# A change to a kernel

A Trainium2 kernel in raw Bass. Each change is traced through the code before it is run; then its result is given, and at the end why.

## The inputs

From the reference program:

~~~python
D_MODEL = 1024
BATCH = 1
SEQ = 2048
DEPTH = 1
DEC_BATCH = 1
DEC_SEQ = 32
PAST_LEN = 2048
CHUNK = 64
CONV_DIM = D_MODEL // 2
CONV_W = 3
N_HEADS = 8
HEAD_DIM = 64
ATT_DIM = N_HEADS * HEAD_DIM
QBLOCK = 128
FORGET_BIAS = 2.0
LN_EPS = 1e-5
ALPHA = (2.0 * DEPTH) ** 0.25
BETA = (8.0 * DEPTH) ** -0.25
IN_COLS = 4 * CONV_DIM + 3 * ATT_DIM + N_HEADS + ATT_DIM + 2 * D_MODEL
kernel_name = "hybrid_shortconv_fox_stream_step"
_drawn_inputs = setup_inputs
def setup_inputs(seed: int = 0) -> dict:
    key = jax.random.key(seed)
    ks = jax.random.split(key, 18)
    n = jax.random.normal
    f32 = jnp.float32
    return {
        "x_prompt": n(ks[0], (BATCH, SEQ, D_MODEL), f32),
        "x_sample": n(ks[1], (DEC_BATCH, DEC_SEQ, D_MODEL), f32),
        "cache_k": n(ks[2], (DEPTH, DEC_BATCH, PAST_LEN, N_HEADS, HEAD_DIM), f32),
        "cache_v": n(ks[3], (DEPTH, DEC_BATCH, PAST_LEN, N_HEADS, HEAD_DIM), f32),
        "cache_logf": jax.nn.log_sigmoid(FORGET_BIAS + n(ks[4], (DEPTH, DEC_BATCH, PAST_LEN, N_HEADS), f32)),
        "state_conv": n(ks[5], (DEPTH, DEC_BATCH, CONV_W - 1, CONV_DIM), f32),
        "ln_in_g": 1.0 + 0.02 * n(ks[6], (D_MODEL,), f32),
        "ln_in_b": 0.02 * n(ks[7], (D_MODEL,), f32),
        "w_in": n(ks[8], (DEPTH, D_MODEL, IN_COLS), f32) * D_MODEL ** -0.5,
        "b_f": FORGET_BIAS + 0.1 * n(ks[9], (DEPTH, N_HEADS), f32),
        "conv_w": n(ks[10], (DEPTH, CONV_W, CONV_DIM), f32) * CONV_W ** -0.5,
        "w_proj_a": n(ks[11], (DEPTH, CONV_DIM, D_MODEL), f32) * (CONV_DIM ** -0.5 * BETA),
        "w_proj_b": n(ks[12], (DEPTH, ATT_DIM, D_MODEL), f32) * (ATT_DIM ** -0.5 * BETA),
        "w_out": n(ks[13], (DEPTH, D_MODEL, D_MODEL), f32) * (D_MODEL ** -0.5 * BETA),
        "ln_g": 1.0 + 0.02 * n(ks[14], (DEPTH, D_MODEL), f32),
        "ln_b": 0.02 * n(ks[15], (DEPTH, D_MODEL), f32),
    }
def setup_inputs(seed=0):
    import zlib
    import numpy as np
    out = dict(_drawn_inputs(seed))
    spreads = {}
    factors = {'cache_k': 6.839,
     'cache_v': 5.028,
     'cache_logf': 8.0,
     'state_conv': 4.178,
     'ln_g': 2.875,
     'ln_b': 2.865}
    for name, (base, spread) in spreads.items():
        noise = np.random.default_rng([zlib.crc32(name.encode()), seed]).standard_normal(out[name].shape)
        drawn = base * np.exp(spread * noise) if base else spread * noise
        out[name] = __import__('jax').numpy.asarray(drawn.astype(out[name].dtype))
    for name, factor in factors.items():
        out[name] = (out[name] * factor).astype(out[name].dtype)
    return out
~~~

## The kernel

This version passes the check below. Parts that the changes do not touch are left out, as marked.

~~~python
from contextlib import ExitStack
import concourse.bass as bass
from concourse import mybir
F32 = mybir.dt.float32
F32R = mybir.dt.float32r
BF16 = mybir.dt.bfloat16
ALU = mybir.AluOpType
ACT = mybir.ActivationFunctionType
AX_X = mybir.AxisListType.X
P = 128
D = 1024
KT = D // P
SEQ = 2048
DEC = 32
PAST = 2048
T = SEQ + DEC
CH = 416
NCH = T // CH
SUB = CH // 4
TAIL = SEQ - (NCH - 1) * CH
H = 8
HD = 64
ATT = H * HD
CONV = 512
CW = 3
NB = SEQ // P
QW = 512
NQ = SEQ // QW
# ... lines 29 to 35 left out
NG = 3
HK = KT // 2
KINDS = [x for j in range(4) for x in (("A1", j), ("KV", j), ("A2", j), ("QZ", j), ("G", 2 * j), ("G", 2 * j + 1))]
PER = len(KINDS)
NSETS = NG * PER
NPRO = 7
# ... lines 42 to 50 left out
PLAIN = ((0, 0), (2, 2), (6, 0), (5, 2), (0, 5), (2, 6), (6, 5), (5, 6))
HIGH_X = (0, 1, 2, 3, 4, 5, 6)
def build(nc, x_prompt, x_sample, cache_k, cache_v, cache_logf, state_conv, ln_in, w_tiles, w_f, b_f,
# ... lines 54 to 66 left out
        vh=dram("v_hi", (T, ATT)), vl=dram("v_lo", (T, ATT)),
# ... lines 68 to 73 left out
    g_out = [nc.alloc_semaphore(name=f"g_out{i}") for i in range(2)]
    lead = lead_tensors(nc)
# ... lines 76 to 81 left out
def tools(nc, ctx, held, tag):
    def sb(name, shape, dt=F32):
        return ctx.enter_context(nc.sbuf_tensor(f"{tag}_{name}", shape, dt))
    def pb(name, shape=(P, 512), dt=F32):
        return ctx.enter_context(nc.psum_tensor(f"{tag}_{name}", list(shape), dt))
    def sem(name):
        held.append(nc.alloc_semaphore(name=f"{tag}_{name}"))
        return held[-1]
# ... lines 90 to 94 left out
    def __call__(self, name, shape, at, dt=F32):
# ... lines 96 to 99 left out
    sb, me = Place(nc, "at"), Stage()
    me.main = sb("main", [P, 2, 4, SEQ], 0, F32R)
    me.km = [sb(f"km{i}", [HD + 4, SEQ], (20480, 43072)[i], F32R) for i in range(2)]
    me.qm = [sb(f"qm{i}", [HD + 4, SEQ], (22528, 45120)[i], F32R) for i in range(2)]
    me.max_in1, me.main_in, me.v_in, me.rows_in = (
        nc.alloc_semaphore(name=f"at_{x}") for x in ("max_in1", "lead_main_in", "lead_v_in", "lead_rows_in"))
# ... lines 106 to 131 left out
    at = LEAD_PER * (i - LEAD_AT)
# ... lines 133 to 135 left out
    at, u = {}, 0
# ... lines 137 to 141 left out
        for what, before in (("k", 2), ("v", 1)):
# ... lines 143 to 159 left out
def front(nc, held, s, g_out, lead, x_prompt, x_sample, ln_in, w_tiles, w_f, b_f, conv_w, cache_logf, state_conv, ident, causal,
          k_prompt, v_prompt, logf_prompt, conv_prompt, k_sample, v_sample, logf_sample, conv_sample):
    with ExitStack() as ctx:
        _, pb, sem = tools(nc, ctx, held, "fr")
        sb = Place(nc, "fr")
# ... lines 165 to 185 left out
        ones = sb("one", [H, 8], 53072)
# ... lines 187 to 194 left out
        v0 = [lead.main[:, 0, 2 + x].rearrange("p (b c) -> p b c", c=P) for x in range(2)]
# ... lines 196 to 222 left out
        w_lo = [sem(f"w_lo{k}") for k in range(NPRO)]
# ... lines 224 to 237 left out
        lead_in, lead_ones, lead_consts = sem("lead_in"), sem("lead_ones"), sem("lead_consts")
# ... lines 239 to 254 left out
        def done(i, idx):
            before, i = len(PLAIN), i - 1
# ... lines 257 to 298 left out
        def _(sp):
            def load_x(n):
                at = GT * (n // NBLK) + P * (n % NBLK)
                rows, q = norm_rows(n), x_in[n % NBLK]
                if n >= NBLK:
                    before = n - NBLK if n < NBLK + 3 else n - 3
# ... lines 305 to 344 left out
            def split_out(i, n, hi, lo):
                tok, w = tokens(i)
                sp.wait_ge(ol_done, n + 1)
                for to, of in ((hi, oh), (lo, ol)):
                    sp.dma_start(s[to][channels(i), tok], of[:, n % 2, 0:w].bitcast(F32)).then_inc(oh_out[n % 2], 16)
            def rows_out(i, what, to, to_sample):
                sp.wait_ge(t_read, uses[what, i, 1] + 1)
# ... lines 352 to 359 left out
            def v_split_out(i, n):
# ... lines 361 to 364 left out
                for to, of in (("vh", oh), ("vl", ol)):
                    src = of[:, n % 2, :].bitcast(F32).rearrange("p (a c) -> p a c", a=NBLK)
# ... lines 367 to 370 left out
            def load_lead():
                sp.wait_ge(x_lo, x_before(NG))
                sp.wait_ge(ol_done, 4 * 9 + 2)
                for to, of in ((km0, s["kh"]), (qm0, s["qh"])):
                    sp.dma_start(to[0:HD, :].bitcast(F32), of[0:HD, 0:SEQ]).then_inc(lead_in, 16)
                sp.wait_ge(ck_out, 32 * NG)
                sp.wait_ge(lead_ones, 2)
# ... lines 378 to 380 left out
                sp.dma_start(mask[:, :], causal).then_inc(lead_in, 16)
            def load_lead_main(n):
                sp.wait_ge(*ck_all)
# ... lines 384 to 402 stand in the diff
                    sp.dma_start(to.bitcast(F32), of).then_inc(lead.max_in1, 16)
            load_x(0)
# ... lines 405 to 421 left out
            for i in range(NSETS + 2):
# ... lines 423 to 478 left out
                if i % PER == 4 and i < NSETS:
                    sp.wait_ge(flo_done, g + 1)
                    n = GT if g < NG - 1 else LAST_PROMPT
                    for x, of in enumerate((fz, fe)):
                        sp.dma_start(s["ck"][x, :, g * GT:g * GT + n], of[:, 0:n]).then_inc(ck_out, 16)
# ... lines 484 to 496 left out
                if n is not None:
# ... lines 498 to 500 left out
                if i == 2 * PER + 14:
                    sp.wait_ge(past_lo, 2)
                    for x, of in enumerate(past_h):
                        at = SEQ + x * PAST // 2
                        sp.dma_start(s["ck"][0, :, at:at + PAST // 2], of[:, :]).then_inc(ck_out, 16)
                    sp.dma_start(s["ck"][1, :, SEQ:SEQ + PAST], past_c[:, :]).then_inc(ck_out, 16)
                    for x, of in enumerate((fz, fe)):
                        sp.dma_start(s["ck"][x, :, SEQ + PAST:CKW], of[:, LAST_PROMPT:LAST_VALID]).then_inc(ck_out, 16)
                if i == 2 * PER + 10:
                    load_lead()
                if 2 * PER + 15 <= i < 2 * PER + 19:
# ... lines 512 to 519 stand in the diff
            sp.wait_ge(oh_out[1], 96 * 4 * NG)
            sp.wait_ge(rb_out, rb_total(8 * NG))
            sp.wait_ge(zb_out, 16 * 4 * NG)
# ... lines 523 to 963 left out
        def _(dve):
# ... lines 965 to 1138 left out
            for i in range(1, NSETS + 2):
# ... lines 1140 to 1271 left out
                if i == 2 * PER + 11:
                    dve.wait_ge(past_sum, 4)
                    tail = slice(LAST_PROMPT, LAST_VALID)
                    dve.tensor_tensor_scan(fcum[:, tail], ones[:, 0:1].broadcast_to([H, DEC]), flf[:, tail], past_c[:, PAST - 1:PAST],
                                           ALU.mult, ALU.add).then_inc(summed, 1)
                if i == 2 * PER + 13:
                    dve.wait_ge(summed, NG + 1)
                    for half in range(2):
                        dve.wait_ge(past_hi, half + 1)
                        at = slice(half * PAST // 2, (half + 1) * PAST // 2)
                        dve.scalar_tensor_tensor(out=past_c[:, at].bitcast(F32R), in0=past_c[:, at], scalar=-8.0,
                                                 in1=past_h[half][:, :], op0=ALU.mult, op1=ALU.subtract)
                    dve.wait_ge(fhi_done, NG + 1)
                    tail = slice(LAST_PROMPT, LAST_VALID)
                    dve.scalar_tensor_tensor(out=fe[:, tail].bitcast(F32R), in0=fcum[:, tail], scalar=-8.0, in1=fz[:, tail],
                                             op0=ALU.mult, op1=ALU.subtract).then_inc(past_lo, 2)
        @block.gpsimd
        def _(pool):
# ... lines 1290 to 1298 left out
            pool.wait_ge(x_lo, x_before(NG))
            for t in (km0, qm0):
                pool.memset(t[HD:HD + 4, :].bitcast(F32), 1.0).then_inc(lead_ones, 1)
# ... lines 1302 to 1312 stand in the diff
            for idx in (0, 2, 5):
                pool.wait_ge(w_lo[idx], NSETS)
            pool.memset(qm1[HD:HD + 4, :].bitcast(F32), 1.0).then_inc(lead_ones, 1)
def project(pe, out, parts):
    for i, (w_hi, w_lo, x_hi, x_lo) in enumerate(parts):
        pe.matmul(out, w_hi, x_hi, start=(i == 0), stop=False)
        pe.matmul(out, w_hi, x_lo, start=False, stop=False)
        last = pe.matmul(out, w_lo, x_hi, start=False, stop=(i == len(parts) - 1))
    return last
def rest(nc, held, s, g_out, lead, cache_k, cache_v, causal, blocks, wpa_tiles, wpb_tiles, w_out, ln_in, ln_out, y_prompt, y_sample):
    with ExitStack() as ctx:
        att = prompt_attention(nc, held, s, g_out, lead, causal)
        sam = sample_attention(nc, held, s, att, cache_k, cache_v, blocks)
        mrg = merge(nc, held, s, g_out, att, sam, wpa_tiles, wpb_tiles)
# ... lines 1327 to 1355 left out
def prompt_attention(nc, held, s, g_out, lead, causal):
    st_ = Stage()
    with ExitStack() as ctx:
        _, pb, sem = tools(nc, ctx, held, "at")
        sb = Place(nc, "at")
        HR = HD + 4
        main = lead.main
        km = lead.km + [sb("km2", [HR, SEQ], 16384, F32R)]
        qm = lead.qm + [sb("qm2", [HR, SEQ], 26624, F32R)]
        RING = 4
        wide_mask = sb("wide_mask", [P, QW], 28672)
        p_hi = sb("p_hi", [P, RING, QW], 30720, F32R)
        p_lo = sb("p_lo", [P, RING, QW], 32768, F32R)
        zb = sb("zb", [HD, 2, SEQ], 34880)
        y = sb("y", [HD + 1, 2, SEQ], 38976)
        rcp_all = sb("rcp_all", [HD, SEQ], 18432)
        y_hi = sb("y_hi", [HD, NQ, QW], 24576, F32R)
        y_lo = sb("y_lo", [HD, NQ, QW], 47168, F32R)
        mask = sb("mask", [P, P], 49344)
        eye, eye_b, mask_b = lead.eye, lead.eye_b, lead.mask_b
        piece_max, row_max, neg_max, neg_rows = lead.piece_max, lead.row_max, lead.neg_max, lead.neg_rows
# ... lines 1377 to 1383 stand in the diff
        const_in, ones_set = sem("const_in"), sem("ones_set")
        main_in = [sem(f"main_in{i}") for i in range(2)]
        max_in = [sem("max_in0"), lead.max_in1, sem("max_in2")]
        m_in = [sem(f"m_in{i}") for i in range(3)]
        s_done = sem("s_done")
        p_done = sem("p_done")
        lo_done = sem("lo_done")
        pv_done = sem("pv_done")
        unit_done = sem("unit_done")
# ... lines 1393 to 1401 stand in the diff
        y_out = [sem(f"y_out{i}") for i in range(NQ)]
        steps = [(q, kb) for q in range(NQ) for kb in range(4 * q + 4)]
        NS = len(steps)
        ends = [steps.index((q, 4 * q + 3)) for q in range(NQ)]
        units = [(i, c) for i in range(NB) for c in range(i // 4 + 1)]
        NU = len(units)
# ... lines 1408 to 1417 stand in the diff
        st_.rows_done = rows_done
        st_.all_p, st_.all_pv, st_.all_read = (lo_done, NS * H + RING), (pv_done, NS * H + RING), (o_read, NQ * H + 2)
        st_.head6_done = pv_done, NS * (H - 1) + RING
        st_.scaled, st_.gated = (y_scaled, NQ * H), (y_gated, NQ * H)
        st_.highs, st_.lows = (yh_done, NQ * H), (yl_done, NQ * H)
        st_.head6_lows = yl_done, NQ * (H - 1)
# ... lines 1424 to 1429 left out
        def y_store(sp, h, q):
            sp.wait_ge(yl_done, NQ * h + q + 1)
            for to, of in ((s["ybh"], y_hi), (s["ybl"], y_lo)):
# ... lines 1433 to 1450 stand in the diff
            def load_max(h):
                rows, m = slice(h * HD, (h + 1) * HD), h % 3
                for to, of in ((km[m][0:HD], s["kh"][rows, 0:SEQ]), (qm[m][0:HD], s["qh"][rows, 0:SEQ]),
                               (km[m][HD:HD + 2], s["ck"][:, h:h + 1, 0:SEQ].rearrange("a h t -> a (h t)"))):
                    sp.dma_start(to.bitcast(F32), of).then_inc(max_in[m], 16)
            def load_main(h):
                rows, b = slice(h * HD, (h + 1) * HD), h % 2
# ... lines 1458 to 1478 stand in the diff
                        sp.wait_ge(ones_set, 2)
                    load_max(h + 2)
                if h == 1:
# ... lines 1482 to 1499 stand in the diff
                d = max(0, kb - 4 * q)
                keys, cols = slice(kb * P, (kb + 1) * P), slice(d * P, QW)
                asked = slice(q * QW + d * P, (q + 1) * QW)
                if st == 0:
                    if h == 0:
# ... lines 1505 to 1511 stand in the diff
                pe.wait_ge(lo_done, NS * h + st + 1)
                bank = s_bank[st % RING]
                diagonal = kb >= 4 * q
                pe.matmul(bank[:, cols], ks[:, b, keys], qs[:, b, asked], start=True, stop=False)
                last = pe.matmul(bank[:, cols], km[h % 3][:, keys], qm[h % 3][:, asked], start=False, stop=not diagonal)
# ... lines 1517 to 1519 left out
            def values(h, b, st):
                q, kb = steps[st]
                d = max(0, kb - 4 * q)
# ... lines 1523 to 1537 stand in the diff
                width = end - c * QW
                if u == 0:
                    pe.wait_ge(max_in[h % 3], 48 * (h // 3 + (1 if h % 3 else 0)))
# ... lines 1541 to 1545 left out
                pe.matmul(bank[:, 0:width], qm[h % 3][0:HD + 2, i * P:(i + 1) * P], km[h % 3][0:HD + 2, c * QW:end],
# ... lines 1547 to 1550 left out
            def head(h, b, more=True, ahead=True):
                for st in range(NS):
                    if st + LEAD < NS:
                        scores(h, b, st + LEAD)
                    elif ahead:
                        scores(h + 1, 1 - b, st + LEAD - NS)
                    if more:
                        for u in step_units(st):
                            unit(h + 1, 1 - b, u, m_bank[u % 2])
# ... lines 1560 to 1570 stand in the diff
                act.wait_ge(y_out[q], 32 * h)
            act.activation(y_hi[:, q, :], y[0:HD, b, q * QW:(q + 1) * QW], ACT.Copy).then_inc(yh_done, 1)
        st_.upper = upper
        def scalar(act):
            act.sem_inc(lo_done, RING)
            act.sem_inc(pv_done, RING)
            act.sem_inc(unit_read, 2)
            act.sem_inc(o_read, 2)
            def probs(h, st):
                q, kb = steps[st]
                cols = slice(max(0, kb - 4 * q) * P, QW)
# ... lines 1582 to 1589 stand in the diff
                    act.wait_ge(m_in[(h - 1) % 3], used(h - 1, 3, 32))
                act.activation(neg_rows[:, :], m_bank[0][0:2 * NB, 0:P], ACT.Copy).then_inc(rows_done, 1)
            for h in range(H):
                for st in range(NS):
# ... lines 1594 to 1606 stand in the diff
                q, kb = steps[st]
                cols = slice(max(0, kb - 4 * q) * P, QW)
                r = st % RING
                dve.wait_ge(p_done, NS * h + st + 1)
                dve.tensor_tensor(p_lo[:, r, cols], s_bank[r][:, cols], p_hi[:, r, cols].bitcast(F32), ALU.subtract)\
                   .then_inc(lo_done, 1)
            def unit(h, u, bank):
                i, c = units[u]
                width = min((c + 1) * QW, (i + 1) * P) - c * QW
# ... lines 1616 to 1619 left out
                else:
                    dve.tensor_tensor_reduce(out=bank[:, 0:width], in0=bank[:, 0:width], in1=wide_mask[:, QW - width:QW],
                                             scale=1.0, scalar=-3e38, op0=ALU.add, op1=ALU.max,
                                             accum_out=piece_max[:, i, c:c + 1]).then_inc(unit_read, 1)
            def whole_max(h):
# ... lines 1625 to 1629 left out
                dve.tensor_scalar(neg_max[:, 0:NB], row_max[:, :], -1.0, None, ALU.mult).then_inc(maxed, 1)
                dve.wait_ge(maxed, 2 * h)
                dve.scalar_tensor_tensor(out=neg_max[:, NB:2 * NB], in0=row_max[:, :], scalar=-1.0,
# ... lines 1633 to 1642 stand in the diff
                        low(h, st + 1)
                    elif more or not b:
                        low(h + 1, 0)
                    if more:
                        for u in step_units(st):
# ... lines 1648 to 1661 stand in the diff
            dve.wait_ge(mask_made, 2)
            low(0, 0)
            for h in range(H):
                if h == 1:
# ... lines 1666 to 1674 stand in the diff
        def gate(pool, h, b, q):
            pool.wait_ge(y_scaled, NQ * h + q + 1)
            at = y[0:HD, b, q * QW:(q + 1) * QW]
            pool.tensor_tensor(at, at, zb[:, b, q * QW:(q + 1) * QW], ALU.mult).then_inc(y_gated, 1)
        def lower(pool, h, b, q):
            pool.wait_ge(yh_done, NQ * h + q + 1)
            pool.tensor_tensor(y_lo[:, q, :], y[0:HD, b, q * QW:(q + 1) * QW], y_hi[:, q, :].bitcast(F32),
# ... lines 1682 to 1701 stand in the diff
    me = Stage()
    with ExitStack() as ctx:
        _, pb, sem = tools(nc, ctx, held, "sa")
        sb = Place(nc, "sa")
# ... lines 1706 to 1708 left out
        HQ = H * DEC
# ... lines 1710 to 1714 left out
        ND = NB // 2
        k_rows = sb("k_rows", [P, NP, 4, ATT], 0)
        v_rows = sb("v_rows", [P, ND, 2, ATT], 0)
        v_hi = sb("v_hi", [P, NB, ATT], 8192, F32R)
# ... lines 1719 to 1721 left out
        p_hi = sb("p_hi", [P, 2, 2 * HQ], 18432, F32R)
        p_lo = sb("p_lo", [P, 2, 2 * HQ], 19456, F32R)
# ... lines 1724 to 1729 left out
        v_lo = sb("v_lo", [P, NB, ATT], 34880, F32R)
# ... lines 1731 to 1740 left out
        row_max, shift, sums, rcp = (small[:, 10 + 2 * i:12 + 2 * i] for i in range(4))
        last_t = [pb(f"t{i}") for i in (2, 3)]
        s_bank = [pb(f"s{i}") for i in range(2)]
        o_bank = [pb(f"o{i}") for i in range(2)]
# ... lines 1745 to 1749 left out
        v_in = [sem(f"v_in{i}") for i in range(ND)]
# ... lines 1751 to 1755 left out
        p_turned, ph_done, pl_done, pv_done, summed, rcp_done = (
            sem("p_turned"), sem("ph"), sem("pl"), sem("pv"), sem("summed"), sem("rcp"))
        rows_done, y_turned, y_done, yh_done, yl_done = (
            sem("rows"), sem("y_turned"), sem("y"), sem("yh"), sem("yl"))
# ... lines 1760 to 1826 left out
        def scalar(act, mrg):
# ... lines 1828 to 1837 left out
            def upper(n):
                rows, cols = turned_part(n)
                act.wait_ge(p_turned, n + 1)
                if n >= 2:
                    act.wait_ge(pv_done, n - 1)
                act.activation(p_hi[0:rows, n % 2, 0:cols], t_bank[n % 4][0:rows, 0:cols], ACT.Copy)\
                   .then_inc(ph_done, 1)
# ... lines 1845 to 1886 left out
            act.activation(y_hi[:, :, :], y[:, :, :], ACT.Copy).then_inc(yh_done, 1)
        def vector(dve, mrg):
# ... lines 1889 to 1894 left out
            def lower(n):
                rows, cols = turned_part(n)
                dve.wait_ge(ph_done, n + 1)
                dve.tensor_tensor(p_lo[0:rows, n % 2, 0:cols], t_bank[n % 4][0:rows, 0:cols],
                                  p_hi[0:rows, n % 2, 0:cols].bitcast(F32), ALU.subtract).then_inc(pl_done, 1)
            dve.wait_ge(pick_in, 16)
            dve.tensor_copy(pick[:, :], pick32[:, :]).then_inc(picked, 1)
            for c in range(NP):
                for t in range(4 * c, 4 * c + 4):
                    dve.wait_ge(k_hi_done, t + 1)
                    at = slice((t % 4) * P, (t % 4 + 1) * P)
# ... lines 1906 to 1912 stand in the diff
            low_v(dve, 4, v_lo_own)
            max_scores(NP - 1)
# ... lines 1915 to 1918 left out
            dve.tensor_scalar(shift, row_max, -SCALE, None, ALU.mult).then_inc(shifted, 1)
            low_v(dve, 5, v_lo_own)
            for n in range(NT):
                lower(n)
                if n == 1:
                    dve.wait_ge(*att.gated)
                    low_v(dve, 2, v_lo_own)
                    low_v(dve, 3, v_lo_own)
                if n in (4, 5):
                    dve.wait_ge(*att.lows)
# ... lines 1929 to 1931 left out
                if n >= NT - 3 and n < NT - 1:
                    g = n - (NT - 3)
                    dve.wait_ge(exped, 2 * NP + 2)
                    dve.tensor_reduce(sums[:, g:g + 1], probs[:, g, :], AX_X, ALU.add).then_inc(summed, 1)
            mrg.low_w(dve, 0, 1)
            dve.wait_ge(summed, 2)
            dve.reciprocal(rcp, sums).then_inc(rcp_done, 1)
            dve.wait_ge(rcp_done, 1)
            dve.wait_ge(pv_done, NT)
# ... lines 1941 to 1947 left out
            for i in range(2):
                rows = slice(i * HD, (i + 1) * HD)
                for a in range(2):
                    own = slice((2 * a + i) * DEC, (2 * a + i + 1) * DEC)
                    o = s_bank[0][rows, :].rearrange("p (g a c) -> p g a c", g=2, a=2)[:, :, a, own]
                    pair = y[rows, :, :].rearrange("p (g a) q -> p g a q", a=2)[:, :, a, :]
                    gate = zb[rows, :, :].rearrange("p (g a) q -> p g a q", a=2)[:, :, a, :]
# ... lines 1955 to 1958 left out
        def tensor(pe, mrg):
            def scores(c):
# ... lines 1961 to 1965 left out
                for g in range(2):
# ... lines 1967 to 1971 left out
                    for a in (2 * g, 2 * g + 1):
                        own = slice(a * HQ + g * P, a * HQ + (g + 1) * P)
# ... lines 1974 to 1991 left out
            def values(n):
# ... lines 1993 to 2000 left out
                for kb in range(2 * n, min(2 * n + 2, NK)):
                    for g in range(2):
                        own = slice((kb % 2) * HQ + g * P, (kb % 2) * HQ + (g + 1) * P)
# ... lines 2004 to 2046 left out
def merge(nc, held, s, g_out, att, sam, wpa_tiles, wpb_tiles):
    me = Stage()
    with ExitStack() as ctx:
        _, pb, sem = tools(nc, ctx, held, "mg")
        sb = Place(nc, "mg")
        YT = CONV // P
        UNIT = YT * CH
        names = ("yah", "yal", "ybh", "ybl")
        at = {(0, "yah"): 22528, (0, "yal"): 44096, (0, "ybh"): 45760, (0, "ybl"): 47424}
# ... lines 2056 to 2060 left out
        w_lo = [sb(f"w_lo{i}", [P, 2 * YT, P], (28672, 21504, 19456, 50896)[i], F32R) for i in range(4)]
        gates = [sb(f"gates{i}", [P, 2, CH], (16384, 17216, 14976, 51920)[i]) for i in range(4)]
        part = sb("part", [P, 2, 2, CH], 42368)
# ... lines 2064 to 2071 left out
        gated, added = sem("gated"), sem("added")
        NT = D // P // 4
        IT = 4 * NCH
        items = [(n, b) for n in range(NCH) for b in range(4)]
# ... lines 2076 to 2079 left out
        me.gated, me.added = gated, added
# ... lines 2081 to 2092 left out
        def load_gates(sp, t, n, b):
# ... lines 2094 to 2096 left out
            own = slice((4 * t + b) * P, (4 * t + b + 1) * P)
# ... lines 2098 to 2108 left out
        me.load_w, me.load_y, me.load_gates, me.step, me.items, me.names = load_w, load_y, load_gates, step, items, names
# ... lines 2110 to 2181 left out
def output_norm(nc, held, s, mrg, w_out, ln_in, ln_out, y_prompt, y_sample):
    me = Stage()
    with ExitStack() as ctx:
        _, pb, sem = tools(nc, ctx, held, "ln")
        sb = Place(nc, "ln")
        N = NB + 1
        w_hi = [sb(f"w_hi{k}", [P, D], 44096 if k == 0 else 46144 if k == 1 else (k - 2) * 2 * D, F32R) for k in range(KT)]
        w_lo = [sb(f"w_lo{k}", [P, D], 45120 if k == 0 else 22528 if k == 1 else (k - 2) * 2 * D + D, F32R) for k in range(KT)]
# ... lines 2190 to 2282 left out
        def tensor(pe):
            pe.wait_ge(w_lo_done, KT)
            for t in range(N):
# ... lines 2286 to 2291 left out
                for half in range(2):
                    cols = slice(half * 512, (half + 1) * 512)
# ... lines 2294 to 2316 left out
        def vector(dve):
# ... lines 2318 to 2332 left out
            def norm(t, pieces):
# ... lines 2334 to 2342 left out
                dve.scalar_tensor_tensor(out=y[b][r], in0=y[b][r], scalar=rstd[r, b:b + 1], in1=shift[r, :],
                                         op0=ALU.mult, op1=ALU.add).then_inc(y_done, 1)
# ... lines 2345 to 2349 left out
            for of in (in_gain, in_shift):
                dve.tensor_scalar(of[:, :], of[:, :], ALPHA, None, ALU.mult).then_inc(in_scaled, 1)
# ... lines 2352 to 2372 left out
        me.tensor, me.scalar, me.vector, me.gpsimd = tensor, scalar, vector, gpsimd
    return me
def tail_loads(sp, s, att, sam, mrg, out):
# ... lines 2376 to 2386 stand in the diff
    mrg.load_gates(sp, 0, 0, 1)
    mrg.load_y(sp, 0, "yah")
    sam.load_new_v(sp)
# ... lines 2390 to 2392 left out
    for q in range(NQ):
        att.y_store(sp, h, q)
    for q in att.y_out:
# ... lines 2396 to 2439 left out
    at = [x + P * j for j in range(4) for x in (xa, c, za, b)]
# ... lines 2441 to 2473 left out
~~~

## The check

Each version is built for the chip and then run in the instruction-level simulator with its race detector on. The run must end, and the outputs must be finite and agree with the reference within bounds. A version can fail by a data race, a semaphore race, a deadlock, NaN or inf, wrong values, a read of memory that it has not written, or a refusal by the build. The simulator fills memory that was never written with NaN and refuses most reads of bytes that still belong to an earlier tile.

## Change 1, to the kernel above

~~~diff
--- before.py
+++ after.py
@@ -384,19 +384,16 @@
                 to, of = ((ks0[0:HD], s["kh"]), (qs0[0:HD], s["ql"]), (ks0[HD:P], s["kl"]), (qs0[HD:P], s["qh"]))[n]
                 sp.dma_start(to.bitcast(F32), of[0:HD, 0:SEQ]).then_inc(lead.main_in, 16)
             def load_lead_v(x, of):
-                sp.dma_start(v0[x][:, :, 0:HD].bitcast(F32), of[0:SEQ, 0:HD].rearrange("(b p) c -> p b c", p=P))\
+                at = slice(x * HD, (x + 1) * HD)
+                sp.dma_start(v0[0][:, :, at].bitcast(F32), of[0:SEQ, 0:HD].rearrange("(b p) c -> p b c", p=P))\
                   .then_inc(lead.v_in, 16)
-            def load_lead_low():
-                for idx in (0, 2, 5):
-                    sp.wait_ge(w_lo[idx], NSETS - 1)
-                load_lead_v(1, s["vl"])
             def load_lead_rows():
                 sp.wait_ge(rows_done, 1)
                 for i in range(2):
                     sp.dma_start(qm0[HD + 2 + i:HD + 3 + i, :].bitcast(F32).rearrange("a (t q) -> a t q", q=P),
                                  neg_rows[i * NB:(i + 1) * NB, :]).then_inc(lead.rows_in, 16)
             def load_lead_next():
-                sp.wait_ge(lead_ones, 7)
+                sp.wait_ge(lead_ones, 6)
                 rows = slice(HD, 2 * HD)
                 for to, of in ((km1[0:HD, :], s["kh"][rows, 0:SEQ]), (qm1[0:HD, :], s["qh"][rows, 0:SEQ]),
                                (km1[HD:HD + 2, :], s["ck"][:, 1:2, 0:SEQ].rearrange("a h t -> a (h t)"))):
@@ -512,8 +509,7 @@
                     load_lead_main(i - 2 * PER - 15)
                 if i == 2 * PER + 19:
                     load_lead_v(0, s["vh"])
-                if i == NSETS - 1:
-                    load_lead_low()
+                    load_lead_v(1, s["vl"])
             for b in range(NBLK):
                 sp.wait_ge(h_out[b], 16 * NG)
             sp.wait_ge(oh_out[0], 64 * 4 * NG)
@@ -1302,11 +1298,10 @@
             pool.wait_ge(lead_ones, 2)
             pool.memset(piece_max[:, :, :], -3e38).then_inc(lead_ones, 1)
             pool.wait_ge(*ck_all)
-            pool.memset(v0[0][:, :, HD:P].bitcast(F32), 1.0).then_inc(lead_ones, 1)
             for idx in (0, 2, 5):
                 pool.wait_ge(w_lo[idx], NSETS - 1)
-            pool.memset(v0[1][:, :, HD:P].bitcast(F32), 0.0).then_inc(lead_ones, 1)
-            pool.wait_ge(lead_ones, 5)
+            pool.memset(v0[1][:, :, 1:P].bitcast(F32), 0.0).then_inc(lead_ones, 1)
+            pool.wait_ge(lead_ones, 4)
             pool.wait_ge(oh_out[0], 64 * 4 * NG)
             pool.wait_ge(oh_out[1], 96 * 4 * NG)
             pool.memset(km1[HD:HD + 4, :].bitcast(F32), 1.0).then_inc(lead_ones, 1)
@@ -1377,7 +1372,12 @@
         sums = sb("sums", [P, NB], 49840)
         rcp = sb("rcp", [P, NB], 49856)
         ks, qs = main[:, :, 0], main[:, :, 1]
-        v_hi, v_lo = (main[:, :, 2 + x].rearrange("p a (b c) -> p a b c", c=P) for x in range(2))
+        v_both, v_first = (main[:, :, 2 + x].rearrange("p a (b c) -> p a b c", c=P) for x in range(2))
+        first_row = sb("first_row", [P, P], 29184, F32R)
+        acc = sb("acc", [P, QW], 29312, F32R)
+        lanes = sb("lanes", [P, 1], 29824)
+        part = sb("part", [P, 2 * NQ, QW], 34880)
+        term = sb("term", [P, QW], 29832)
         s_bank = [pb(f"s{i}") for i in range(RING)]
         o_bank = [pb(f"o{i}") for i in range(2)]
         m_bank = [pb(f"m{i}") for i in range(2)]
@@ -1393,9 +1393,10 @@
         unit_read = sem("unit_read")
         mask_turned, mask_made = sem("mask_turned"), sem("mask_made")
         maxed, split, turned, rows_done = sem("maxed"), sem("split"), sem("turned"), sem("rows_done")
-        o_read = sem("o_read")
-        sum_out, sums_in, rcp_done, rcp_out, rcp_in = (
-            sem("sum_out"), sem("sums_in"), sem("rcp_done"), sem("rcp_out"), sem("rcp_in"))
+        o_read, part_done, closed, acc_scaled, acc_done, first_row_set, lanes_set, v_ready = (
+            sem(x) for x in ("o_read", "part_done", "closed", "acc_scaled", "acc_done", "first_row_set", "lanes_set", "v_ready"))
+        sum_out, rcp_done, rcp_out = sem("sum_out"), sem("rcp_done"), sem("rcp_out")
+        sums_in, rcp_in = ([sem(f"{x}{q}") for q in range(NQ)] for x in ("sums_in", "rcp_in"))
         zb_in = [sem(f"zb_in{i}") for i in range(2)]
         y_scaled = sem("y_scaled")
         y_gated, yh_done, yl_done = sem("y_gated"), sem("yh_done"), sem("yl_done")
@@ -1408,10 +1409,26 @@
         LEAD = 3
         def step_units(st):
             return range(min(NU, st * 4 // 3), min(NU, (st + 1) * 4 // 3))
-        INVERT = 9
-        FINISH = {20 + 4 * q + x + x // 2: (q, x) for x in range(3) for q in range(NQ)}
-        FINISH_LOW = {st + 5: q for st, (q, x) in FINISH.items() if x == 0}
+        INVERT = {15: (0, 0), 23: (0, 1), 35: (0, 2), 12: (1, 3)}
+        SCALE_AT = {24: (0, 0), 0: (1, 1), 2: (1, 2), 18: (1, 3)}
+        GATE_AT = {25: (0, 0), 1: (1, 1), 3: (1, 2), 19: (1, 3)}
+        UPPER_AT = {28: (0, 0), 4: (1, 1), 6: (1, 2), 22: (1, 3)}
+        LOWER_AT = {29: (0, 0), 5: (1, 1), 7: (1, 2), 23: (1, 3)}
+        V_AT = 21
+        PART_AT = {(e + 5) % NS: (0 if e + 5 < NS else 1, q) for q, e in enumerate(ends)}
+        TAKE_AT = {(e + 4) % NS: (0 if e + 4 < NS else 1, q) for q, e in enumerate(ends)}
         TURN = 32
+        def pooled(st):
+            q, kb = steps[st]
+            return kb < 4 * q and kb % 2 == 1
+        def pooled_through(h, st):
+            return sum(map(pooled, range(NS))) * h + sum(map(pooled, range(st + 1)))
+        def added_through(h, q):
+            return pooled_through(h, ends[q]) - 3 * h - q
+        def at_step(plan, h, st):
+            back, q = plan.get(st, (0, None))
+            h -= back
+            return (h, q) if q is not None and h >= 0 else None
         def used(h, slots, per):
             return per * (h // slots + (1 if h % slots else 0))
         st_.eye, st_.mask, st_.eye_b = eye, mask, eye_b
@@ -1433,18 +1450,23 @@
                 sp.dma_start(to[h * HD:(h + 1) * HD, q * QW:(q + 1) * QW], of[:, q, :].bitcast(F32))\
                   .then_inc(y_out[q], 16)
         def sum_store(sp, h, q):
-            sp.wait_ge(o_read, NQ * h + q + 3)
-            sp.dma_start(s["sums"][h:h + 1, q * QW:(q + 1) * QW], y[HD:HD + 1, h % 2, q * QW:(q + 1) * QW])\
+            sp.wait_ge(part_done, NQ * h + q + 1)
+            sp.dma_start(s["sums"][h:h + 1, q * QW:(q + 1) * QW], part[HD:HD + 1, (NQ * h + q) % (2 * NQ), :])\
               .then_inc(sum_out, 16)
-        def sums_load(sp, h):
-            sp.wait_ge(sum_out, 64 * h + 64)
-            sp.dma_start(sums[:, :], s["sums"][h:h + 1, :].rearrange("a (p b) -> (a p) b", p=P)).then_inc(sums_in, 16)
-        def rcp_store(sp, h):
-            sp.wait_ge(rcp_done, h + 1)
-            sp.dma_start(s["rcps"][h:h + 1, :].rearrange("a (p b) -> (a p) b", p=P), rcp[:, :]).then_inc(rcp_out, 16)
-        def rcp_load(sp, h):
-            sp.wait_ge(rcp_out, 16 * h + 16)
-            sp.dma_start(rcp_all[:, :], s["rcps"][h:h + 1, :].broadcast_to([HD, SEQ])).then_inc(rcp_in, 16)
+        def sums_load(sp, h, q):
+            sp.wait_ge(sum_out, 16 * (NQ * h + q) + 16)
+            sp.dma_start(sums[:, 4 * q:4 * q + 4], s["sums"][h:h + 1, q * QW:(q + 1) * QW].rearrange("a (p b) -> (a p) b", p=P))\
+              .then_inc(sums_in[q], 16)
+        def rcp_store(sp, h, q):
+            sp.wait_ge(rcp_done, NQ * h + q + 1)
+            sp.dma_start(s["rcps"][h:h + 1, q * QW:(q + 1) * QW].rearrange("a (p b) -> (a p) b", p=P), rcp[:, 4 * q:4 * q + 4])\
+              .then_inc(rcp_out, 16)
+        def rcp_load(sp, h, q):
+            sp.wait_ge(rcp_out, 16 * (NQ * h + q) + 16)
+            if h:
+                sp.wait_ge(y_scaled, NQ * (h - 1) + q + 1)
+            sp.dma_start(rcp_all[:, q * QW:(q + 1) * QW], s["rcps"][h:h + 1, q * QW:(q + 1) * QW].broadcast_to([HD, QW]))\
+              .then_inc(rcp_in[q], 16)
         st_.y_store, st_.sum_store, st_.sums_load, st_.rcp_store, st_.rcp_load = (
             y_store, sum_store, sums_load, rcp_store, rcp_load)
         def sync(sp, sam):
@@ -1458,21 +1480,18 @@
                 for to, of in ((ks[0:HD, b], s["kh"][rows, 0:SEQ]), (qs[0:HD, b], s["ql"][rows, 0:SEQ]),
                                (ks[HD:P, b], s["kl"][rows, 0:SEQ]), (qs[HD:P, b], s["qh"][rows, 0:SEQ])):
                     sp.dma_start(to.bitcast(F32), of).then_inc(main_in[b], 16)
-                for to, of in ((v_hi, s["vh"]), (v_lo, s["vl"])):
-                    sp.dma_start(to[:, b, :, 0:HD].bitcast(F32), of[0:SEQ, rows].rearrange("(b p) c -> p b c", p=P))\
-                      .then_inc(main_in[b], 16)
+                for x, of in enumerate((s["vh"], s["vl"])):
+                    sp.dma_start(v_both[:, b, :, x * HD:(x + 1) * HD].bitcast(F32),
+                                 of[0:SEQ, rows].rearrange("(b p) c -> p b c", p=P)).then_inc(main_in[b], 16)
             for h in range(H):
                 if h == 0:
                     sp.dma_start(mask[:, :], causal).then_inc(const_in, 16)
-                if h:
-                    sum_store(sp, h - 1, 3)
-                    sums_load(sp, h - 1)
-                    rcp_store(sp, h - 1)
-                    rcp_load(sp, h - 1)
+                if h > 1:
+                    sp.wait_ge(y_gated, NQ * (h - 1))
                 sp.dma_start(zb[:, h % 2], s["zb"][h * HD:(h + 1) * HD, 0:SEQ]).then_inc(zb_in[h % 2], 16)
                 if h + 1 < H:
                     if h:
-                        sp.wait_ge(pv_done, NS * h + RING)
+                        sp.wait_ge(closed, 3 * h)
                     load_main(h + 1)
                 if h + 2 < H:
                     if h == 0:
@@ -1482,18 +1501,32 @@
                     sam.early_loads(sp)
                 if h == H - 1:
                     sam.key_loads(sp)
+                if h:
+                    sum_store(sp, h - 1, 3)
+                    y_store(sp, h - 1, 1)
+                    y_store(sp, h - 1, 2)
+                    sums_load(sp, h - 1, 3)
                 sum_store(sp, h, 0)
+                sums_load(sp, h, 0)
+                if h:
+                    rcp_store(sp, h - 1, 3)
+                    rcp_load(sp, h - 1, 3)
+                rcp_store(sp, h, 0)
                 sum_store(sp, h, 1)
+                rcp_load(sp, h, 0)
+                sums_load(sp, h, 1)
                 if h:
-                    y_store(sp, h - 1, 0)
+                    y_store(sp, h - 1, 3)
+                rcp_store(sp, h, 1)
+                rcp_load(sp, h, 1)
                 sum_store(sp, h, 2)
-                if h:
-                    y_store(sp, h - 1, 1)
+                if h < H - 1:
+                    y_store(sp, h, 0)
+                sums_load(sp, h, 2)
                 if h + 1 < H:
                     max_rows(sp, h + 1)
-                if h:
-                    y_store(sp, h - 1, 2)
-                    y_store(sp, h - 1, 3)
+                rcp_store(sp, h, 2)
+                rcp_load(sp, h, 2)
         def tensor(pe):
             def scores(h, b, st):
                 q, kb = steps[st]
@@ -1505,7 +1538,7 @@
                         pe.wait_ge(lead.main_in, 64)
                         pe.wait_ge(lead.rows_in, 32)
                     if h == 1:
-                        pe.wait_ge(ones_set, 4)
+                        pe.wait_ge(ones_set, 3)
                     if h:
                         pe.wait_ge(main_in[b], used(h, 2, 96))
                         pe.wait_ge(m_in[h % 3], used(h, 3, 32))
@@ -1523,15 +1556,23 @@
                 cols = slice(d * P, QW)
                 if h == 0 and st == 0:
                     pe.wait_ge(lead.v_in, 32)
+                if st == 0:
+                    pe.wait_ge(v_ready, 2 * h + 2)
                 if kb == 0:
                     pe.wait_ge(o_read, NQ * h + q + 1)
                 pe.wait_ge(lo_done, NS * h + st + 1 + RING)
                 r = st % RING
                 o = o_bank[q % 2][:, cols]
-                pe.matmul(o, v_hi[:, b, kb, :], p_hi[:, r, cols], start=(kb == 0), stop=False)
-                pe.matmul(o, v_hi[:, b, kb, :], p_lo[:, r, cols], start=False, stop=False)
-                pe.matmul(o, v_lo[:, b, kb, :], p_hi[:, r, cols], start=False, stop=(kb == 4 * q + 3))\
-                  .then_inc(pv_done, 1)
+                pe.matmul(o, v_both[:, b, kb, :], p_hi[:, r, cols], start=(kb == 0), stop=False)
+                last = pe.matmul(o, v_both[:, b, kb, :], p_lo[:, r, cols], start=False, stop=False)
+                if not pooled(st):
+                    last = pe.matmul(o, v_first[:, b, kb, :], p_hi[:, r, cols], start=False, stop=(q == 0 and kb == 3))
+                last.then_inc(pv_done, 1)
+            def close(h, q):
+                if h == 0 and q == 1:
+                    pe.wait_ge(first_row_set, 2)
+                pe.wait_ge(acc_done, added_through(h, q))
+                pe.matmul(o_bank[q % 2][:, :], first_row[:, :], acc[:, :], start=False, stop=True).then_inc(closed, 1)
             def unit(h, b, u, bank):
                 i, c = units[u]
                 end = min((c + 1) * QW, (i + 1) * P)
@@ -1560,11 +1601,16 @@
                         if st == TURN:
                             turn(h + 1)
                     values(h, b, st)
+                    if h and st == 0:
+                        close(h - 1, NQ - 1)
+                    if st - 1 in ends[1:-1]:
+                        close(h, ends.index(st - 1))
             pe.matmul(m_bank[1][:, 0:P], mask_b[:, :], eye_b[:, :], start=True, stop=True).then_inc(mask_turned, 1)
             for st in range(LEAD):
                 scores(0, 0, st)
             for h in range(H):
                 head(h, h % 2, h < H - 1, h < H - 1)
+            close(H - 1, NQ - 1)
         def upper(act, h, b, q):
             act.wait_ge(y_gated, NQ * h + q + 1)
             if h:
@@ -1582,8 +1628,21 @@
                 r = st % RING
                 act.wait_ge(s_done, NS * h + st + 1)
                 act.wait_ge(pv_done, NS * h + st + 1)
+                before = (h, st - RING) if st >= RING else (h - 1, st - RING + NS)
+                if before[0] >= 0 and pooled(before[1]):
+                    act.wait_ge(acc_scaled, pooled_through(*before))
                 act.activation(p_hi[:, r, cols], s_bank[r][:, cols], ACT.Exp, scale=SCALE)
                 act.activation(s_bank[r][:, cols], s_bank[r][:, cols], ACT.Exp, scale=SCALE).then_inc(p_done, 1)
+            def copy_part(h, q):
+                n = NQ * h + q
+                if q:
+                    act.wait_ge(closed, 3 * h + q)
+                else:
+                    act.wait_ge(pv_done, NS * h + ends[q] + 1 + RING)
+                if n >= 2 * NQ:
+                    act.wait_ge(sum_out, 16 * (n - 2 * NQ + 1))
+                    act.wait_ge(o_read, n - 2 * NQ + 3)
+                act.activation(part[HD:2 * HD, n % (2 * NQ), :], o_bank[q % 2][HD:2 * HD, :], ACT.Copy).then_inc(part_done, 1)
             def copy_rows(h):
                 act.wait_ge(turned, h)
                 if h > 1:
@@ -1594,13 +1653,17 @@
                     probs(h, st)
                     if h < H - 1 and st == TURN + 1:
                         copy_rows(h + 1)
-                    if st in FINISH and FINISH[st][1] == 2 and h:
-                        upper(act, h - 1, 1 - h % 2, FINISH[st][0])
-        def invert(dve, h):
-            dve.wait_ge(sums_in, 16 * h + 16)
+                    if at_step(PART_AT, h, st):
+                        copy_part(*at_step(PART_AT, h, st))
+                    job = at_step(UPPER_AT, h, st)
+                    if job and job[0] < H - 1:
+                        upper(act, job[0], job[0] % 2, job[1])
+            copy_part(H - 1, NQ - 1)
+        def invert(dve, h, q):
+            dve.wait_ge(sums_in[q], 16 * h + 16)
             if h:
-                dve.wait_ge(rcp_out, 16 * h)
-            dve.reciprocal(rcp[:, :], sums[:, :]).then_inc(rcp_done, 1)
+                dve.wait_ge(rcp_out, 16 * (NQ * (h - 1) + q) + 16)
+            dve.reciprocal(rcp[:, 4 * q:4 * q + 4], sums[:, 4 * q:4 * q + 4]).then_inc(rcp_done, 1)
         st_.invert = invert
         def vector(dve, sam):
             def low(h, st):
@@ -1633,10 +1696,12 @@
                                          in1=neg_max[:, 0:NB].bitcast(F32), op0=ALU.mult, op1=ALU.subtract)\
                    .then_inc(split, 1)
             def take(h, b, q):
-                dve.wait_ge(pv_done, NS * h + ends[q] + 1 + RING)
+                dve.wait_ge(part_done, NQ * h + q + 1)
                 if h > 1:
                     dve.wait_ge(yl_done, NQ * (h - 1))
-                dve.tensor_copy(y[:, b, q * QW:(q + 1) * QW], o_bank[q % 2][0:HD + 1, :]).then_inc(o_read, 1)
+                o = o_bank[q % 2]
+                dve.scalar_tensor_tensor(out=y[0:HD, b, q * QW:(q + 1) * QW], in0=part[HD:2 * HD, (NQ * h + q) % (2 * NQ), :], scalar=lanes[HD:2 * HD, :],
+                                         in1=o[0:HD, :], op0=ALU.mult, op1=ALU.add).then_inc(o_read, 1)
             def head(h, b, more=True):
                 for st in range(NS):
                     if st + 1 < NS:
@@ -1648,14 +1713,15 @@
                             unit(h + 1, u, m_bank[u % 2])
                         if st == TURN - 2:
                             whole_max(h + 1)
-                    if st - 2 in ends[:-1]:
-                        take(h, b, ends.index(st - 2))
-                    if b and st == 1:
-                        take(h - 1, 1 - b, NQ - 1)
-                    if st == INVERT and h:
-                        invert(dve, h - 1)
-                if b:
-                    take(h, b, NQ - 1)
+                    job = at_step(TAKE_AT, h, st)
+                    if job:
+                        take(job[0], job[0] % 2, job[1])
+                    if at_step(INVERT, h, st):
+                        invert(dve, *at_step(INVERT, h, st))
+            dve.memset(lanes[:, :], 1.0).then_inc(lanes_set, 1)
+            dve.wait_ge(lanes_set, 1)
+            dve.memset(lanes[HD:HD + 1, :], 0.0).then_inc(lanes_set, 1)
+            dve.wait_ge(lanes_set, 2)
             dve.memset(wide_mask[:, 0:QW - P], 0.0).then_inc(mask_made, 1)
             dve.wait_ge(mask_turned, 1)
             dve.tensor_copy(wide_mask[:, QW - P:QW], m_bank[1][:, 0:P]).then_inc(mask_made, 1)
@@ -1666,9 +1732,10 @@
                     dve.wait_ge(const_in, 16)
                     sam.masks(dve)
                 head(h, h % 2, h < H - 1)
+            take(H - 1, (H - 1) % 2, NQ - 1)
         def scale(pool, h, b, q):
+            pool.wait_ge(rcp_in[q], 16 * h + 16)
             if q == 0:
-                pool.wait_ge(rcp_in, 16 * h + 16)
                 pool.wait_ge(zb_in[b], 16 * (h // 2 + 1))
             at = y[0:HD, b, q * QW:(q + 1) * QW]
             pool.tensor_tensor(at, at, rcp_all[:, q * QW:(q + 1) * QW], ALU.mult).then_inc(y_scaled, 1)
@@ -1682,20 +1749,52 @@
                                ALU.subtract).then_inc(yl_done, 1)
         st_.scale, st_.gate, st_.lower = scale, gate, lower
         def gpsimd(pool, sam):
+            def free_first_channel(h):
+                b = h % 2
+                if h:
+                    pool.wait_ge(main_in[b], used(h, 2, 96))
+                else:
+                    pool.wait_ge(lead.v_in, 32)
+                pool.tensor_copy(v_first[:, b, :, 0:1], v_both[:, b, :, HD:HD + 1].bitcast(F32)).then_inc(v_ready, 1)
+                pool.wait_ge(v_ready, 2 * h + 1)
+                pool.memset(v_both[:, b, :, HD:HD + 1].bitcast(F32), 1.0).then_inc(v_ready, 1)
+            free_first_channel(0)
+            pool.wait_ge(v_ready, 2)
             for t in (km[2], qm[2]):
                 pool.memset(t[HD:HR, :].bitcast(F32), 1.0).then_inc(ones_set, 1)
             pool.wait_ge(ones_set, 2)
-            pool.memset(v_hi[:, 1, :, HD:P].bitcast(F32), 1.0).then_inc(ones_set, 1)
-            pool.memset(v_lo[:, 1, :, HD:P].bitcast(F32), 0.0).then_inc(ones_set, 1)
+            pool.memset(v_first[:, 1, :, 1:P].bitcast(F32), 0.0).then_inc(ones_set, 1)
+            pool.memset(first_row[:, 1:P].bitcast(F32), 0.0).then_inc(first_row_set, 1)
+            pool.memset(first_row[:, 0:1].bitcast(F32), 1.0).then_inc(first_row_set, 1)
             for q in g_out:
                 pool.wait_ge(q, 32 * 4 * NG)
             sam.clear_queries(pool)
-            for h in range(1, H):
+            def first_channel(h, st):
+                q, kb = steps[st]
+                r, n = st % RING, pooled_through(h, st)
+                own = v_first[:, h % 2, kb, 0:1].bitcast(F32)
+                pool.wait_ge(p_done, NS * h + st + 1)
+                if kb == 1:
+                    if n > 1:
+                        pool.wait_ge(closed, 3 * h + q - 1)
+                    pool.tensor_scalar(acc[:, :], p_hi[:, r, :].bitcast(F32), own, None, ALU.mult).then_inc(acc_scaled, 1)
+                else:
+                    added = n - 3 * h - q
+                    if added > 1:
+                        pool.wait_ge(acc_done, added - 1)
+                    pool.tensor_scalar(term[:, :], p_hi[:, r, :].bitcast(F32), own, None, ALU.mult).then_inc(acc_scaled, 1)
+                    pool.wait_ge(acc_scaled, n)
+                    pool.tensor_tensor(acc[:, :], acc[:, :].bitcast(F32), term[:, :], ALU.add).then_inc(acc_done, 1)
+            for h in range(H):
                 for st in range(NS):
-                    if st in FINISH_LOW:
-                        lower(pool, h - 1, 1 - h % 2, FINISH_LOW[st])
-                    if st in FINISH and FINISH[st][1] < 2:
-                        (scale, gate)[FINISH[st][1]](pool, h - 1, 1 - h % 2, FINISH[st][0])
+                    if h + 1 < H and st == V_AT:
+                        free_first_channel(h + 1)
+                    if pooled(st):
+                        first_channel(h, st)
+                    for plan, what in ((LOWER_AT, lower), (SCALE_AT, scale), (GATE_AT, gate)):
+                        job = at_step(plan, h, st)
+                        if job and job[0] < H - 1:
+                            what(pool, job[0], job[0] % 2, job[1])
         st_.sync, st_.tensor, st_.scalar, st_.vector, st_.gpsimd = sync, tensor, scalar, vector, gpsimd
     return st_
 def sample_attention(nc, held, s, att, cache_k, cache_v, blocks):
@@ -1906,7 +2005,7 @@
                     dve.tensor_tensor(kT[c % 2][1][:, :, at], four(t), kT[c % 2][0][:, :, at].bitcast(F32), ALU.subtract)\
                        .then_inc(k_lo_done, 1)
                 if c == 0:
-                    att.invert(dve, H - 1)
+                    att.invert(dve, H - 1, NQ - 1)
                 if c:
                     max_scores(c - 1)
             dve.wait_ge(*att.head6_lows)
@@ -2376,11 +2475,11 @@
     h = H - 1
     att.sum_store(sp, h, 3)
     sam.load_v(sp, 0)
-    att.sums_load(sp, h)
+    att.sums_load(sp, h, 3)
     sam.load_v(sp, 1)
-    att.rcp_store(sp, h)
+    att.rcp_store(sp, h, 3)
     sam.load_v(sp, 2)
-    att.rcp_load(sp, h)
+    att.rcp_load(sp, h, 3)
     sam.load_v(sp, 3)
     sp.wait_ge(sam.scored, 6)
     mrg.load_gates(sp, 0, 0, 0)
~~~

### Trace

1. Hunks in diff order.
- Front SP: `load_lead_v(x)` fills `v0[0]` columns 0:64 (vh) and 64:128 (vl), both at i = 2*PER+19. `load_lead_low` goes. `lead_ones` target 7 becomes 6.
- Front Pool: the `v0[0]` ones memset goes; `v0[1]` is zeroed in 1:P; wait 5 becomes 4.
- Tiles: `v_both`, `v_first`, `first_row` 29184, `acc` 29312, `lanes` 29824, `term` 29832, `part` 34880.
- Semaphores: `part_done`, `closed`, `acc_scaled`, `acc_done`, `first_row_set`, `lanes_set`, `v_ready`; `sums_in` and `rcp_in` per q.
- Step plans, per-q DMAs, and a new SP order.
- PE: third matmul skipped on `pooled` steps, `close` added. ACT: `copy_part`. DVE: `take`, `invert` per q. Pool: `free_first_channel`, `first_channel`.
- Tail: per-q calls for head 7.

2. `lead_ones` count: km0 and qm0 give 2, piece_max 3, `v0[1]` 4, km1 5, qm1 6. Waits 4 and 6 match. `lead.v_in` still reaches 32.

3. Removed block: the w_lo waits protected SP's write into `v0[1]`. SP no longer writes it; Pool keeps `wait_ge(w_lo[idx], NSETS - 1)` before its memset. The vl load now targets `v0[0]`, whose columns 64:128 Pool used to write after `ck_all`; `load_lead_main` on SP waits for `ck_all` first. Is vl in DRAM that early? It is stored in the same loop as vh, which was already loaded at that step; the exact completion wait is in omitted lines.

4. Mathematics. Columns 0:64 of `v_both` give v_hi·p, columns 65:128 give v_lo·p, and column 64 is saved to `v_first` column 0 then set to 1.0, so bank row 64 is the sum. `take` adds `part[64:128]*lanes`, with lanes[64] = 0, to rows 0:64. Channel 0's low part comes from `v_first`, or on pooled steps from `acc`, summed over keys by `first_row` whose column 0 is ones. Pooled steps have kb < 4q, hence full width. The result is algebraically complete, with an additional v_lo·p_lo.

5. Unwritten bytes? `v_first[:,0]` 1:P is cleared in front, `[:,1]` in attention, and column 0 by the copy. PE waits `v_ready` 2h+2, and `ones_set` 3 for head 1: km2, qm2, v_first. `first_row_set` 2 precedes the first `close`. `part` is written only in rows 64:128 and read only there.

6. Does `part` collide with `zb`? Both span 34880..38976, but `zb` has 64 partitions and `part` uses 64..127. The sample `v_lo` also starts at 34880. Head 7 uses part slots 4..7, which are pieces 2 and 3, written after `att.gated`; that follows its takes, and its sum stores through rcp. Pieces 4 and 5 are y's b=0, behind `head6_lows`. The small tiles end at 29312, 29824, 29825, 30344, below p_hi at 30720. Merge's `w_lo0` (28672..29696) overlaps acc, but DVE writes it after `take(7,3)`, which waits `part_done`, which followed `closed` 24. Other holders of 29184..30720 are not printed.

7. Counts. NS = 40, ends 3, 11, 23, 39. Pooled steps per head: 0+2+4+6 = 12; adds 1+3+5 = 9. `added_through(h,1)` = 12h+2-3h-1 = 9h+1; q=2 gives 9h+4; q=3 gives 9h+9. All match `acc_done`. A new `acc` at kb=1 waits `closed` 3h+q-1, so the old one was read. At kb=3, the wait `acc_scaled` n covers both acc and term; the next term waits `acc_done` added-1.

8. Slot reuse of p_hi: ACT at st+4 waits `acc_scaled` for a pooled st. Head 6's last pooled step is 35, and probs(39) waits for it, so `head6_done` on `pv_done` also covers Pool's scalar reads of `v_first` before `key_loads` overwrite them. For head 7, probs(39) waits for its last pooled step in the same way.

9. PSUM. values(12) starts o_bank[0] after take(h,0); close(h,1) then writes o_bank[1]. `copy_part` waits `closed` 3h+1, and `take` waits `part_done`. values(24) waits for take(h,1). close(h-1,3) follows values(h,0) in another bank, and values(4) waits for take(h-1,3). ACT and DVE never read the bank together. `start` fires only at kb=0, so `close` accumulates onto set bits.

10. Is y ordered before `scale`, now that `sum_store` waits only `part_done`? The chain passes through `rcp_done`, incremented on DVE by `invert(q)`: take at 7, 15, 27, next 3 against invert at 15, 23, 35, next 12. DVE is strict FIFO as the Trainium skill's TensorE page says, and the later instruction carries the increment. The existing past_c, then fe `.then_inc(past_lo, 2)` shape relies on the same completion. Suspicion closed by that chain.

11. Shared DMA semaphores: can `sum_out` mix? sum_store(h-1,3) is waited by sums_load(h-1,3) before sum_store(h,0); each later store is likewise loaded before the next. Every rcp_store is waited by its rcp_load before the next. `y_out[q]` is protected by `upper`'s 32*h. main_in adds 6×16 = 96, matching. No wait can be met by mixed increments.

12. Reload hazards: `closed` 3h is signalled after values(h,0), so it covers everything the dropped pv_done wait covered, km slots included. Loading zb for h waits `y_gated` 4(h-1), i.e. head h-2 done. rcp_load waits the former `y_scaled`. sums columns are reloaded only after SP waited for that q's previous rcp_done. part slot n waits sum_out for n-8 and o_read n-5, i.e. take n-8.

13. Deadlock, middle head. DVE 3 needs ACT 4, needing `closed` 3h from PE 0, needing Pool's previous head. DVE 12 needs sums_load(h-1,3), behind y_store(h-1,2): Pool 7, ACT 6, Pool 3, Pool 2, rcp_load(h-1,2) from the previous head. DVE 15 needs sum_store(h,0) from ACT 8. Pool 18 needs rcp_load(h-1,3) from DVE 12. Pool 24 needs rcp_load(h,0), after ACT 16 and DVE 15. DVE 23 needs sums_load(h,1), ahead of y_store(h-1,3). ACT 28 needs Pool 25, which needs close(h,2) from PE 24. DVE 35 needs y_store(h,0), Pool 29. Pool 21 needs load_main(h+1), issued at head start. All edges point backwards in time. Head 0: negative jobs drop out. Head 7: inverts q0..2 run in the loop, q3 in the sample, and the tail issues the q3 DMAs; y_store(7,0) is skipped and left to the tail.

14. Operands. `take` has SBUF inputs part and lanes, both starting at 64, and one PSUM input: within the Trainium skill's VectorE rule comparing SBUF start partitions. Pool touches only SBUF. ACT's copy reads PSUM and writes SBUF. acc is written as F32R; term is F32. sums chunks [128, 4] use the same mapping in both directions.

15. Nothing printed fails. The riskiest new access is `part` on zb's columns, closed by the disjoint partitions and `att.gated`; next is v_first's column against `key_loads`, closed by ACT's `acc_scaled` wait. Residual risk is the unprinted owners of 29184..30720 and the omitted tail. The forecast is a pass.

Verdict before the run: it passes the check (chance of passing: 79 in 100).

### Result

The version passed the check.

## Why change 1 passed

A near version failed with a data race:

~~~text
RaceCondition: Serialization hazard (Pool instruction with Q7 core 4 writing SBUF partitions 64-79 then Pool instruction with Q7 core 0 writing SBUF partitions 64-79): the earlier instruction is Pool instruction #33 and engine Pool is only synchronized with Pool instructions through #32 when the current instruction issues; two Q7 cores both reading, or both writing, the same 16 SBUF partitions at the same time can corrupt data and hang the Pool engine (seen on trn2 hardware). Make the Pool engine wait for the earlier instruction's completion before it issues the current one.
Earlier instruction:
[cut]
~~~

From that version to this one:

~~~diff
--- before.py
+++ after.py
@@ -1760,4 +1760,5 @@
                 pool.memset(v_both[:, b, :, HD:HD + 1].bitcast(F32), 1.0).then_inc(v_ready, 1)
             free_first_channel(0)
+            pool.wait_ge(v_ready, 2)
             for t in (km[2], qm[2]):
                 pool.memset(t[HD:HR, :].bitcast(F32), 1.0).then_inc(ones_set, 1)
~~~

The easiest place to break is the start of the attention Pool program. `free_first_channel(0)` ends with a memset of `v_both[:, b, :, HD:HD + 1]`, whose operand starts at partition 0. Q7 core 4 therefore writes partitions 64-79. The next instruction is `pool.memset(t[HD:HR, :].bitcast(F32), 1.0)`. It starts at partition 64, so its core 0 writes partitions 64-67, inside the same 16.

The bytes differ, yet the message's rule forbids two cores both writing the same 16 partitions at the same time.

The wait inside the helper, `pool.wait_ge(v_ready, 2 * h + 1)`, covers only the `tensor_copy`. The memset brings `v_ready` to 2, and the added `pool.wait_ge(v_ready, 2)` makes Pool wait for it.

The near version lacks only that line. Its message names core 4 then core 0 on partitions 64-79, with Pool synchronized through #32. Likely #32 is the copy, #33 the `v_both` memset, and the later instruction the first `t[HD:HR, :]` memset.

The rule comes from the message. The GPSIMD page of the Trainium skill supports its basis: consecutive Pool instructions are no barrier between cores. Pool waits for the two `t[HD:HR, :]` memsets with `pool.wait_ge(ones_set, 2)`, and the attention Pool operands printed after that start at partition 0, so their cores line up; `sam.clear_queries(pool)` is not printed.

The trace in hindsight. The forecast was right, but no step tested the place where the near version broke. Step 5 took `v_ready` as a PE wait only, and step 14 checked Pool operands for memory, not start partition. Neither weighed `pool.wait_ge(v_ready, 2)`. In steps 7 to 13 `closed`, `acc_done`, slot reuse and step order recount correctly.

Steps 3, 6 and 15 leaned on left-out lines: the completion wait of the `vl` store, the other holders of 29184..30720, and the tail. The run settles these for the checker; the chip is not run.

To carry over. When a change puts a Pool instruction starting at partition 0 in front of one starting at partition 64, count the Q7 cores from each operand's start, and look for a wait or an explicit drain that covers the earlier instruction's completion even where the bytes are disjoint.
